# A change to a kernel

A Trainium2 kernel in raw Bass. Each change is traced through the code before it is run; then its result is given, and at the end why.

## The inputs

From the reference program:

~~~python
D_MODEL = 1024
BATCH = 1
SEQ = 1024
DEPTH = 2
DEC_BATCH = 8
DEC_SEQ = 1
PAST_LEN = 256
PAGE_SIZE = 128
MLSTM_HEADS = 4
MLSTM_DV = D_MODEL // 2 // MLSTM_HEADS
MLSTM_DK = MLSTM_DV // 2
MLSTM_CHUNK = 128
FOX_HEADS = 8
FOX_DH = D_MODEL // 2 // FOX_HEADS
Q_BLOCK = 128
RWKV_DH = 64
RWKV_HEADS = D_MODEL // RWKV_DH
RWKV_DECAY_RANK = 64
RWKV_A_RANK = 64
RWKV_G_RANK = 128
FFN_HIDDEN = -(-8 * D_MODEL // (3 * 256)) * 256
EPS = 1e-6
GN_EPS = 64e-5
IN_SIZES = (MLSTM_HEADS * MLSTM_DK, MLSTM_HEADS * MLSTM_DK, MLSTM_HEADS * MLSTM_DV, MLSTM_HEADS * MLSTM_DV,
            MLSTM_HEADS, MLSTM_HEADS, FOX_HEADS * FOX_DH, FOX_HEADS * FOX_DH, FOX_HEADS * FOX_DH, FOX_HEADS)
IN_COLS = sum(IN_SIZES)
MIX_WIDTH = MLSTM_HEADS * MLSTM_DV + FOX_HEADS * FOX_DH
kernel_name = 'mlstm_fox_rwkv7_hybrid_step'
~~~

The reference program's inputs, by name, type and shape:

~~~text
x_prompt: float32 [1, 1024, 1024]
x_sample: float32 [8, 1, 1024]
cache_fox_k: float32 [1, 20, 128, 8, 64]
cache_fox_v: float32 [1, 20, 128, 8, 64]
cache_fox_lf: float32 [1, 20, 128, 8]
state_mlstm_c: float32 [1, 8, 4, 64, 128]
state_mlstm_n: float32 [1, 8, 4, 64]
state_mlstm_m: float32 [1, 8, 4]
state_rwkv_s: float32 [1, 8, 16, 64, 64]
state_rwkv_shift: float32 [1, 8, 1024]
page_table: int32 [8, 2]
norm_g: float32 [2, 4, 1024]
hyb_w_in: float32 [1, 1024, 3088]
mlstm_i_bias: float32 [1, 4]
mlstm_f_bias: float32 [1, 4]
mlstm_out_g: float32 [1, 512]
fox_f_bias: float32 [1, 8]
hyb_w_out: float32 [1, 1024, 1024]
rwkv_mix: float32 [1, 6, 1024]
rwkv_w_r: float32 [1, 1024, 1024]
rwkv_w_k: float32 [1, 1024, 1024]
rwkv_w_v: float32 [1, 1024, 1024]
rwkv_w_o: float32 [1, 1024, 1024]
rwkv_w0: float32 [1, 1024]
rwkv_w1: float32 [1, 1024, 64]
rwkv_w2: float32 [1, 64, 1024]
rwkv_a0: float32 [1, 1024]
rwkv_a1: float32 [1, 1024, 64]
rwkv_a2: float32 [1, 64, 1024]
rwkv_g1: float32 [1, 1024, 128]
rwkv_g2: float32 [1, 128, 1024]
rwkv_k_k: float32 [1, 1024]
rwkv_k_a: float32 [1, 1024]
rwkv_r_k: float32 [1, 16, 64]
rwkv_ln_w: float32 [1, 1024]
rwkv_ln_b: float32 [1, 1024]
ffn_w_gate: float32 [2, 1024, 2816]
ffn_w_up: float32 [2, 1024, 2816]
ffn_w_down: float32 [2, 2816, 1024]
~~~

## The kernel

This version passes the check below. Parts that the changes do not touch are left out, as marked.

~~~python
import math
from contextlib import ExitStack
import numpy as np
import concourse.bass as bass
from concourse import mybir
F32 = mybir.dt.float32
F32R = mybir.dt.float32r
I32 = mybir.dt.int32
ALU = mybir.AluOpType
ACT = mybir.ActivationFunctionType
AX = mybir.AxisListType
P = 128
D = 1024
TP = 1024
NS = 8
T = TP + NS
KT = D // P
NCH = 3
CH = T // NCH
NT = TP // P
# ... lines 21 to 28 left out
FH, DH = 8, 64
# ... lines 30 to 32 left out
START = 1
LN2 = math.log(2.0)
class Steps:
    def __init__(self, sem, names):
        self.sem, self.names = sem, list(names)
    def __getitem__(self, name):
        return self.names.index(name) + 1
    def of(self, name, n):
        return n * len(self.names) + self[name]
    def chain(self, eng, ins, name, n=None):
        ins.then_inc(self.sem, 1)
        eng.wait_ge(self.sem, (self[name] if n is None else self.of(name, n)) + START)
class Order:
    def __init__(self, sem, names, ahead, first, end, items):
        self.sem, self.value, self.done = sem, {}, 0
# ... lines 48 to 53 left out
    def turn(self, name, n):
        self.done += 1
        assert self.value[name, n] == self.done, (name, n)
        return 1
def decoder_step(nc, io):
    with ExitStack() as ctx:
# ... lines 60 to 68 left out
        def sem(name):
            sems.append(ctx.enter_context(nc.semaphore(name)))
            return sems[-1]
# ... lines 72 to 76 left out
        ident = sb("ident", [P, P])
# ... lines 78 to 90 left out
        def at(region, name, shape, offset, dt=F32):
            n = 4 * int(np.prod(shape[1:]))
            assert offset % 32 == 0 and offset + n <= SIZE[region], (name, offset, n, SIZE[region])
            return nc.alloc_sbuf_tensor_at(name, shape, dt, offset=base[region] + offset)
# ... lines 95 to 108 left out
        ROW = T * 4
# ... lines 110 to 121 left out
        PS = ctx.enter_context(nc.psum_tensor("PS", [P, 8, 512], F32))
        def chunks(ap):
# ... lines 124 to 126 left out
        proj = dram("proj", [24 * P, T])
# ... lines 128 to 182 left out
        def load_x_sync(sp):
# ... lines 184 to 187 left out
            for name, shape in (("norm_g", "l i (k p) -> (l i k) p"), ("rwkv_mix", "o i (k p) -> (o i k) p"),
# ... lines 189 to 191 left out
                src = io[name].rearrange(shape or "o (k p) -> (o k) p", **({"h": 2} if "h d" in shape else {"p": P}))
# ... lines 193 to 212 left out
        def x_copy(eng_copy, half, t):
            src = PS[:, half, :].rearrange("p (k n) -> p k n", k=4)
# ... lines 215 to 287 left out
        def load_w(sp, u, k, src, dst=None):
# ... lines 289 to 318 left out
        def load_pairs(sp, name, pairs, w, c0=0, k_off=0):
# ... lines 320 to 323 left out
        def store_scalar(act, name, pairs, dst, row0, s0, func=ACT.Copy, k_off=0):
# ... lines 325 to 345 left out
        def ffn_sync(sp, l):
# ... lines 347 to 349 left out
            def body(g, n):
                with sp.Fori(0, n) as i:
                    load_w(sp, 0, g * 8 + (i + k0), wg[:, :, bass.ds(g * (HG * P) + i * P, P)])
                    load_w(sp, 1, g * 8 + (i + k1), wu[:, :, bass.ds(g * (HG * P) + i * P, P)])
                with sp.Fori(0, KT // 2) as i:
                    for u, k in ((0, k0), (1, k1)):
                        load_w(sp, u, g * 8 + (i + (k + n)), wd[:, bass.ds(g * HG, n), bass.ds(i * (2 * P) + P * u, P)])
            ffn_groups(sp, body)
        def ffn_gpsimd(pool, l):
            k0, k1 = plan[f"ffn{l}"]
            def body(g, n):
                for count, kts, off in ((n, KT, 0), (KT // 2, n, n)):
                    with pool.Fori(0, count) as i:
                        for u, k in ((0, k0), (1, k1)):
                            split_w(pool, u, g * 8 + (i + (k + off)), kts, g * 16 + (2 * i + (k0 + k1 + 2 * off + u + 1)))
            ffn_groups(pool, body)
        def ffn_tensor(pe, l, r):
            k0, k1 = plan[f"ffn{l}"]
            def body(g, n):
                with pe.Fori(0, n) as i:
                    for u, k in ((0, k0), (1, k1)):
                        tile_products(pe, u, g * 8 + (i + k), act_hi, act_lo, KT, act_ready, KT * r)
                with pe.Fori(0, KT // 2) as i:
                    for u, k in ((0, k0), (1, k1)):
                        tile_products(pe, u, g * 8 + (i + (k + n)), hid_hi, hid_lo, n, hid_ready, g * HG + l * HT)
            ffn_groups(pe, body)
        def ffn_scalar(act, l):
            k0, k1 = plan[f"ffn{l}"]
            h0 = l * HT
            def body(g, n):
                with act.Fori(0, n) as i:
                    act.wait_ge(psum_full[0], g * 8 + (i + (k0 + 1)) + START)
                    act.wait_ge(hid_ready, g * HG + (i + h0) + START)
                    nc.scalar.activation(chunks(sg[:, :]), banks(0), ACT.Silu).then_inc(psum_free[0], 1)
                    act.wait_ge(psum_free[1], g * 8 + (i + (k1 + 1)) + START)
                    nc.scalar.copy(hid_hi[:, bass.ds(i, 1), :], hf[:, 0:1, :]).then_inc(hid_hi_ready, 1)
            ffn_groups(act, body)
        def ffn_vector(dve, l, m):
# ... lines 388 to 392 left out
            def body(g, n):
                with dve.Fori(0, n) as i:
                    dve.wait_ge(psum_free[0], g * 8 + (i + (k0 + 1)) + START)
                    dve.wait_ge(psum_full[1], g * 8 + (i + (k1 + 1)) + START)
                    nc.vector.tensor_tensor(chunks(hf[:, 0, :]), banks(1), chunks(sg[:, :]), ALU.mult).then_inc(psum_free[1], 1)
                    dve.wait_ge(hid_hi_ready, g * HG + (i + (h0 + 1)) + START)
                    nc.vector.tensor_tensor(hid_lo[:, bass.ds(i, 1), :], hf[:, 0:1, :],
                                            hid_hi[:, bass.ds(i, 1), :].bitcast(F32), ALU.subtract).then_inc(hid_ready, 1)
                with dve.Fori(0, KT // 2) as i:
                    for u, k in ((0, k0), (1, k1)):
                        dve.wait_ge(psum_full[u], g * 8 + (i + (k + n + 1)) + START)
                        tile = oT[:, bass.ds(2 * i + u, 1), :].rearrange("p o (c n) -> p (o c) n", c=NCH)
                        nc.vector.tensor_tensor(tile, banks(u), tile, ALU.add).then_inc(psum_free[u], 1)
            ffn_groups(dve, body)
        mix = dram("mix", [D, T])
        mrow = dram("mrow", [2, MH, TP])
        frow = dram("frow", [FH, TP])
        lfs = dram("lfs", [2, MH, NS])
        g_ig, g_lf, g_ff, g_t0, g_t1, g_b, g_M, g_wi = (
# ... lines 412 to 414 left out
        fresh = at("o", "fresh", [FH, TP], 7168)
        mask_st = at("o", "mask_st", [P, P], 11264)
        mask_ts = at("o", "mask_ts", [P, P], 11776)
# ... lines 418 to 424 left out
        GV = Steps(sem("gv"), "fresh minit lf lff F starts b g".split()
# ... lines 426 to 446 left out
        def gates_gpsimd(pool):
# ... lines 448 to 452 left out
            pool.memset(mask_ts[:, :], 0.0).then_inc(gp, 1)
# ... lines 454 to 460 left out
        def gates_cols_tensor(pe):
            pe.wait_ge(GA.sem, GA["em"] + START)
            pe.wait_ge(GV.sem, GV["bM"] + START)
# ... lines 464 to 469 left out
            nc.tensor.transpose(PS[0:NS, 2, P:P + FH], g_ff[:, TP:T], ident[0:FH, 0:FH]).then_inc(cols_full, 1)
        def gates_scalar(act):
            row = lambda ap: ap.rearrange("p (c n) -> p c n", c=NCH)
# ... lines 473 to 476 left out
            nc.scalar.copy(row(g_ff[:, :]), PS[64:64 + FH, 0:3, 0:CH]).then_inc(psum_free[0], 1)
# ... lines 478 to 483 left out
        def gates_exp_scalar(act):
            act.wait_ge(gp, 1 + START)
            act.wait_ge(GV.sem, GV["bM"] + START)
            nc.scalar.activation(g_wi[0:MH, 0:TP], g_wi[0:MH, 0:TP], ACT.Exp).then_inc(GA.sem, 1)
            nc.scalar.activation(pack[32:32 + MH, :], g_t0[0:MH, 0:TP], ACT.Exp).then_inc(GA.sem, 1)
            nc.scalar.activation(pack[64:64 + MH, :], g_b[0:MH, 0:TP], ACT.Exp, scale=-1.0).then_inc(GA.sem, 1)
        def gates_vector(dve):
            by_chunk = lambda ap: ap.rearrange("p (c n) -> p c n", c=NT)
            last = lambda ap, c: ap[0:MH, P * c + P - 1:P * c + P]
            dve.wait_ge(xt_full[0], NT + 1 + START)
            GV.chain(dve, nc.vector.memset(fresh[:, :], 1.0), "fresh")
            GV.chain(dve, nc.vector.memset(m_in[:, :], 0.0), "minit")
            dve.wait_ge(GA.sem, GA["fln"] + START)
# ... lines 497 to 503 stand in the diff
            GV.chain(dve, nc.vector.tensor_tensor(pack[0:MH, :], g_ig[0:MH, 0:TP], g_b[0:MH, 0:TP], ALU.subtract), "g")
            for c in range(NT):
                s = slice(P * c, P * c + P)
                GV.chain(dve, nc.vector.tensor_tensor_scan(g_M[0:MH, s], pack[0:MH, s], pack[0:MH, s], m_in[:, c:c + 1], ALU.max, ALU.max), f"M{c}")
                GV.chain(dve, nc.vector.tensor_tensor(m_in[:, c + 1:c + 2], last(g_b, c), last(g_M, c), ALU.add), f"m{c}")
            M3 = by_chunk(g_M[0:MH, 0:TP])
            m3 = m_in[:, 0:NT].rearrange("p (c o) -> p c o", o=1).broadcast_to([MH, NT, P])
            GV.chain(dve, nc.vector.tensor_tensor(by_chunk(g_wi[0:MH, 0:TP]), m3, M3, ALU.subtract), "wi")
            GV.chain(dve, nc.vector.tensor_tensor(by_chunk(g_t0[0:MH, 0:TP]), by_chunk(pack[0:MH, :]),
                                                  M3[:, :, P - 1:P].broadcast_to([MH, NT, P]), ALU.subtract), "wk")
            GV.chain(dve, nc.vector.tensor_tensor(g_b[0:MH, 0:TP], g_b[0:MH, 0:TP], g_M[0:MH, 0:TP], ALU.add), "bM")
        def gates_cols_vector(dve):
# ... lines 516 to 518 left out
            nc.vector.tensor_copy(lf_tok[:, :, :], PS[:, 2, 0:NT * FH].rearrange("p (c h) -> p c h", h=FH)).then_inc(cols_done, 1)
            nc.vector.tensor_copy(lf_sam[:, :], PS[0:NS, 2, P:P + FH]).then_inc(cols_done, 1)
# ... lines 521 to 524 left out
        AV = DV + 1
# ... lines 526 to 538 left out
        MT = Steps(sem("ml_pe"), "tr st kv num ht".split())
        MA = Steps(sem("ml_act"), "va e num sq abs ln rs".split())
        MV = Steps(sem("ml_dve"), "kw zg se".split() + [f"c{c}" for c in range(NT)] + "den r r2 ss t fac hn out".split())
        MP = Steps(sem("ml_pool"), "z qw".split())
# ... lines 543 to 548 left out
        def mlstm_sync(sp):
# ... lines 550 to 552 left out
            def body(n, e, i):
                sp.wait_ge(MV.sem, (i * (2 * len(MV.names)) + (e - 1) * len(MV.names) if e == 1 else i * (2 * len(MV.names))) + START)
                src = lambda row, p: proj[bass.ds(n * p + row, p), :]
                sp.dma_start(ml_q[e][:, :], src(0, DK)).then_inc(ml_in[e], 16)
                sp.dma_start(ml_k[e][:, :], src(256, DK)).then_inc(ml_in[e], 16)
                sp.dma_start(ml_v[e][:, :], src(512, P)).then_inc(ml_in[e], 16)
                sp.dma_start(ml_o[e][:, :], src(1024, P)).then_inc(ml_in[e], 16)
                sp.dma_start(ml_M[e][:, :], mrow[0, bass.ds(n, 1), :].broadcast_to([P, TP])).then_inc(ml_in[e], 16)
                sp.dma_start(ml_wi[e][:, :], mrow[1, bass.ds(n, 1), :].broadcast_to([DK, TP])).then_inc(ml_in[e], 16)
# ... lines 562 to 567 left out
        def mlstm_tensor(pe):
            pe.wait_ge(cols_done, 3 + START)
            def body(n, e, i):
# ... lines 571 to 597 left out
        def mlstm_scalar(act):
            def body(n, e, i):
# ... lines 600 to 611 left out
                nc.scalar.activation(ml_ln[:, :], ml_t[:, :], ACT.Ln, bias=EPS_C, scale=1.0 / DV).then_inc(MA.sem, 1)
                act.wait_ge(MA.sem, MA.of("ln", n) + START)
                nc.scalar.activation(ml_rs[:, :], ml_ln[:, :], ACT.Exp, scale=-0.5).then_inc(MA.sem, 1)
                mlstm_store_scalar(act, n, e, i)
            heads_of(act, body)
        def mlstm_gpsimd(pool):
            def body(n, e, i):
                pool.wait_ge(ml_in[e], i * 96 + 96 + START)
                pool.wait_ge(MV.sem, n * len(MV.names) + START)
                by = lambda ap: ap.rearrange("p (c n) -> p c n", c=NT)
                nc.gpsimd.tensor_tensor(ml_e[:, :, :], by(ml_M[e][:, :]), mask_st[:, :].rearrange("p (o n) -> p o n", o=1).broadcast_to([P, NT, P]),
                                        ALU.add).then_inc(MP.sem, 1)
                nc.gpsimd.tensor_tensor(ml_qw[:, :], ml_q[e][:, 0:TP], ml_wi[e][:, :], ALU.mult).then_inc(MP.sem, 1)
# ... lines 625 to 628 left out
        def mlstm_vector(dve):
# ... lines 630 to 633 left out
            def body(n, e, i):
                N = len(MV.names)
                dve.wait_ge(MT.sem, MT.of("tr", n) + START)
                nc.vector.scalar_tensor_tensor(ml_kw[:, :, :], PS[:, 0, :].rearrange("p (c k) -> p c k", c=NT), DK ** -0.5,
                                               column(32, n).broadcast_to([P, NT, DK]), ALU.mult, ALU.mult).then_inc(MV.sem, 1)
                dve.wait_ge(MP.sem, MP.of("z", n) + START)
                nc.vector.tensor_tensor(ml_e[:, :, :], ml_e[:, :, :], column(0, n).broadcast_to([P, NT, P]), ALU.subtract).then_inc(MV.sem, 1)
# ... lines 641 to 646 left out
                for c in range(NT):
                    dst = ml_c[:, c + 1, 0:AV]
                    if c:
                        dve.wait_ge(MV.sem, MV.of(f"c{c - 1}", n) + START)
                    nc.vector.scalar_tensor_tensor(dst, ml_c[:, c, 0:AV], ml_wi[e][:, P * c + P - 1:P * c + P], bank3(c)[0:DK],
                                                   ALU.mult, ALU.add).then_inc(MV.sem, 1)
# ... lines 653 to 655 left out
                MV.chain(dve, nc.vector.reciprocal(ml_r[:, :], ml_den[:, :]), "r", n)
                MV.chain(dve, nc.vector.tensor_tensor(ml_r2[:, :], ml_r[:, :], ml_r[:, :], ALU.mult), "r2", n)
                MV.chain(dve, nc.vector.tensor_reduce(ml_ss[:, :], ml_sq[:, :, :], AX.X, ALU.add), "ss", n)
# ... lines 659 to 661 left out
                MV.chain(dve, nc.vector.tensor_tensor(ml_hn[:, :, :], ml_num[:, :, 0:DV],
                                                      ml_fac[:, :].rearrange("p (c o) -> p c o", o=1).broadcast_to([P, NT, DV]), ALU.mult), "hn", n)
                dve.wait_ge(MT.sem, MT.of("ht", n) + START)
                out_g = vecs[:, bass.ds(n + VEC["mlstm_out_g"], 1)]
# ... lines 666 to 838 stand in the diff
            def put(name, shape, dt=F32):
                a = off[0]
                off[0] += (4 * int(np.prod(shape[1:])) + 31) // 32 * 32
                places[name] = (region, a)
# ... lines 843 to 845 left out
        BF = NS * FH
# ... lines 847 to 888 left out
        EP = Steps(sem("d_pool"), "z1 z2 tri s1 s2 g1 g2".split())
        ET = Steps(sem("d_pe"), "turn rep bias st pt pv sum hm".split())
        EA = Steps(sem("d_act"), "tm rep winter wintra em exp pt of0 of1 sq ln rs".split())
# ... lines 892 to 898 stand in the diff
            sp.dma_start(d_fm[:, :, :], proj.rearrange("(k p) t -> p k t", p=P)[:, :, TP:T]).then_inc(d_fm_in, 16)
            sp.dma_start(d_C[:, :, :], io["state_mlstm_c"][0].rearrange("b h (r d) v -> (b h r) d v", r=R4)).then_inc(d_state_in, 16)
            sp.dma_start(d_n4[:, :], io["state_mlstm_n"][0].rearrange("b h (r d) -> (b h r) d", r=R4)).then_inc(d_state_in, 16)
# ... lines 902 to 915 left out
            for b in range(NS):
                if b >= 2:
                    sp.wait_ge(d_kq_done, 2 * b - 2 + START)
                sp.dma_start(d_qb[b % 2][:, :], sam[b:b + 1, 1536:2048].broadcast_to([P, FH * DH])).then_inc(d_q_in[b % 2], 16)
                for p in range(NPAGES):
# ... lines 921 to 924 left out
                    sp.dma_start(d_k[i % 2][:, :], io["cache_fox_k"][0, bass.ds(page, 1)].rearrange("o t h d -> (o t) (h d)")).then_inc(d_k_in[i % 2], 16)
                    sp.dma_start(d_v[:, i, :], io["cache_fox_v"][0, bass.ds(page, 1)].rearrange("o t h d -> (o t) (h d)")).then_inc(d_v_in, 16)
                    sp.dma_start(d_lf[:, p, FH * b:FH * b + FH], io["cache_fox_lf"][0, bass.ds(page, 1)].rearrange("o t h -> (o t) h")).then_inc(d_lf_in, 16)
# ... lines 928 to 935 left out
            sp.dma_start(mix[512:1024, TP:T].rearrange("(j p) t -> p j t", p=P), d_of[:, :, :]).then_inc(d_out, 16)
            sp.wait_ge(EV.sem, EV["hm3"] + START)
            sp.dma_start(io["s_mlstm_m"][0].rearrange("b (h o) -> (b h) o", o=1), d_sum[:, DV + 2:DV + 3], allow_slow_non_contiguous=True).then_inc(d_out, 16)
            sp.dma_start(mix[0:512, TP:T].rearrange("(j p) t -> p j t", p=P), d_hm[:, :, :]).then_inc(d_out, 16)
# ... lines 940 to 946 stand in the diff
                                              base=-1, pattern=[[-1, P]], channel_multiplier=1), "tri")
            for name, base, m in (("s1", 0, 1), ("s2", R4 - 1, -1)):
                EP.chain(pool, pool.affine_select(out=d_spread[:, :], in_=d_spread[:, :], compare_op=ALU.is_ge, fill=0.0,
                                                  base=base, pattern=[[m, P]], channel_multiplier=-m * R4), name)
            for name, base, m in (("g1", 0, 1), ("g2", R4 - 1, -1)):
# ... lines 952 to 958 stand in the diff
            mm.then_inc(ET.sem, 1)
            pe.wait_ge(EP.sem, EP["g2"] + START)
            pe.wait_ge(d_rows_in, 16 * (2 + 2 * MH) + START)
# ... lines 962 to 965 left out
            nc.tensor.matmul(PS[:, 7, BF:2 * BF], ones[0:FH, :], d_ld[:, :, :].rearrange("p b h -> p (b h)"), start=False, stop=True)
            nc.tensor.matmul(PS[:, 7, 0:BF], d_tri[:, :], d_lf[:, 0, :], start=True, stop=False)
            nc.tensor.matmul(PS[:, 7, 0:BF], ones[:, :], d_lf[:, 1, :], start=False, stop=False)
            nc.tensor.matmul(PS[:, 7, 0:BF], ones[0:FH, :], d_ld[:, :, :].rearrange("p b h -> p (b h)"), start=False, stop=True).then_inc(ET.sem, 1)
            pe.wait_ge(EV.sem, EV["bias"] + START)
# ... lines 971 to 993 left out
            nc.tensor.transpose(PS[:, 4, 0:BH], d_hn[:, :], ident[0:BH, 0:BH]).then_inc(ET.sem, 1)
# ... lines 995 to 998 left out
            act.wait_ge(ET.sem, ET["turn"] + START)
# ... lines 1000 to 1057 left out
            dve.wait_ge(ET.sem, ET["bias"] + START)
# ... lines 1059 to 1072 left out
            dve.wait_ge(ET.sem, ET["sum"] + START)
# ... lines 1074 to 1102 left out
        RW = {n: i * D for i, n in enumerate("rkvsag")}
# ... lines 1104 to 1110 left out
        LORA = {"w": ("rwkv_w1", "rwkv_w2", 64, ACT.Tanh, "s"), "a": ("rwkv_a1", "rwkv_a2", 64, ACT.Copy, "a"),
# ... lines 1112 to 1185 left out
        def mixes_scalar(act):
            stores = S0
            for n, (m, _) in enumerate(MIXES):
# ... lines 1189 to 1197 left out
                _, _, rank, func, out = LORA[m]
# ... lines 1199 to 1207 left out
                for j in range(KT):
# ... lines 1209 to 1211 left out
                    dst = chunks(stage[:, u, :])
# ... lines 1213 to 1233 left out
        GH = 2 * GP
# ... lines 1235 to 1296 left out
        def scan_sync(sp):
            sp.wait_ge(SC["region"], 1 + START)
            tile = lambda ap: ap.rearrange("(q p) t -> p q t", p=P)
            for k in range(-4, ITEMS + 1):
                n, o = k + 4, k - 1
                if n < ITEMS:
                    c, g = item(n)
                    part = lambda name: tile(rw[RW[name] + W4 * g:RW[name] + W4 * g + W4, P * c:P * c + P])
# ... lines 1305 to 1330 left out
        def scan_gpsimd(pool):
# ... lines 1332 to 1353 left out
            for k in range(-2, ITEMS + 1):
# ... lines 1355 to 1389 left out
                    tt(q_o[:, o % 2, :, :], q_y[:, :, :], f_f[:, o % 4, :, :], ALU.mult).then_inc(BG.sem, BG.turn("be", o))
                    pool.wait_ge(BG.sem, BG.of("be", o))
                    tt(q_o[:, o % 2, :, :], q_o[:, o % 2, :, :], f_e[:, o % 4, :, :], ALU.add).then_inc(BG.sem, BG.turn("o", o))
                if 0 <= i < ITEMS:
# ... lines 1394 to 1396 left out
                    spread = lambda w, blocks: i_X[:, i % 2, w, :, :].rearrange("p h (r t) -> p h r t", r=1).broadcast_to([P, GH, blocks, 32])
# ... lines 1398 to 1410 left out
        def scan_tensor(pe):
            mm = nc.tensor.matmul
            def turn(src):
                for q in range(GP):
                    ins = nc.tensor.transpose(PS[:, 4, P * q:P * q + P], src[:, q, :], ident[:, :])
                return ins
            def sums(mask, src, b):
                return mm(PS[:, b, :], mask[:, :], wide(src), start=True, stop=True)
            def scores(b, left, right):
                for q in range(GP):
                    for e in range(2):
                        ins = mm(PS[:, b + e, P * q:P * q + P], left[half(e), q, :], right[half(e), q, :], start=True, stop=True)
                return ins
# ... lines 1424 to 1573 left out
                    pe.wait_ge(BG.sem, BG.of("R", s))
# ... lines 1575 to 1632 left out
                        act.wait_ge(BG.sem, BG.of("R", s - 1))
# ... lines 1634 to 1695 left out
                        act.wait_ge(BG.sem, BG.of("be", o))
# ... lines 1697 to 1700 left out
                        act.wait_ge(BG.sem, BG.of("be", s - 4))
# ... lines 1702 to 1881 left out
        def rwd_vector(dve):
# ... lines 1883 to 1886 left out
            R = e_rows
# ... lines 1888 to 1945 left out
        def _(sp):
# ... lines 1947 to 1969 left out
        def _(pool):
# ... lines 1971 to 1986 left out
        def _(pe):
# ... lines 1988 to 2015 left out
        def _(act):
# ... lines 2017 to 2049 left out
        def _(dve):
# ... lines 2051 to 2092 left out
def kernel(**inputs):
# ... lines 2094 to 2098 left out
    arrays, io = {}, {}
    for name in _INS:
        a = _np.ascontiguousarray(inputs[name])
        arrays[f"in_{name}_dram"] = a
        io[name] = nc.dram_tensor(f"in_{name}_dram", a.shape, _mybir.dt.from_np(a.dtype), kind="ExternalInput").ap()
    for i, (name, shape) in enumerate(_OUTS):
        io[name] = nc.dram_tensor(f"out_{i}_dram", shape, _mybir.dt.float32, kind="ExternalOutput").ap()
# ... lines 2106 to 2108 left out
~~~

## The check

Each version is built for the chip and then run in the instruction-level simulator with its race detector on. The run must end, and the outputs must be finite and agree with the reference within bounds. A version can fail by a data race, a semaphore race, a deadlock, NaN or inf, wrong values, a read of memory that it has not written, or a refusal by the build. The simulator fills memory that was never written with NaN and refuses most reads of bytes that still belong to an earlier tile. The race detector takes semaphore waits and drains, with what follows from them, as order. Queue order serves between TensorE's matmuls and transposes, except in the row-tile case below; on another engine it does not order a compute instruction's write after an earlier compute instruction's read, whatever the distance. It also counts as data races, when nothing orders them, two engines on one PSUM bank and 32-partition quadrant, reads included; two matmuls from different row tiles of one tiling mode into one bank and quadrant; and two Pool instructions in which different Q7 cores both read or both write the same 16 partitions, the cores being counted from each operand's start partition. A wait on an engine's compute instruction covers its earlier compute instructions. Most reads of SBUF or PSUM bytes last written under another tensor's name are refused, padding included.

## Change 1, to the kernel above

~~~diff
--- before.py
+++ after.py
@@ -497,7 +497,7 @@
             GV.chain(dve, nc.vector.scalar_tensor_tensor(g_lf[0:MH, :], g_t0[0:MH, :], 0.0, g_t1[0:MH, :], ALU.min, ALU.subtract), "lf")
             dve.wait_ge(GA.sem, GA["xln"] + START)
             GV.chain(dve, nc.vector.scalar_tensor_tensor(g_ff[:, :], g_ff[:, :], 0.0, g_M[:, :], ALU.min, ALU.subtract), "lff")
-            GV.chain(dve, nc.vector.tensor_tensor_scan(g_t1[:, 0:TP], fresh[:, :], g_ff[:, 0:TP], 0.0, ALU.mult, ALU.subtract), "F")
+            GV.chain(dve, nc.vector.tensor_tensor_scan(g_t1[:, 0:TP], fresh[:, :], g_ff[:, 0:TP], 0.0, ALU.mult, ALU.add), "F")
             GV.chain(dve, nc.vector.memset(by_chunk(fresh[:, :])[:, :, 0:1], 0.0), "starts")
             GV.chain(dve, nc.vector.tensor_tensor_scan(g_b[0:MH, 0:TP], fresh[0:MH, :], g_lf[0:MH, 0:TP], 0.0, ALU.mult, ALU.add), "b")
             dve.wait_ge(gp, 1 + START)
@@ -666,173 +666,259 @@
                 nc.vector.scalar_tensor_tensor(ml_out[:, :].rearrange("p (b n) -> p b n", b=2), PS[:, 3:5, :], out_g,
                                                ml_o[e][:, 0:TP].rearrange("p (b n) -> p b n", b=2), ALU.mult, ALU.mult).then_inc(MV.sem, 1)
             heads_of(dve, body)
-        FB = 3 * ROW + 4096
-        fx_q, fx_k, fx_v, fx_F = ([at("hl", f"{n}{e}", [p, w], e * FB + off) for e in range(2)] for n, p, w, off in (
-            ("fx_q", DH, T, 0), ("fx_k", DH, T, ROW), ("fx_v", DH, T, 2 * ROW), ("fx_F", P, TP, 3 * ROW)))
-        fx_s = [at("hl", f"fx_s{e}", [P, TP], 2 * FB + 4096 * e) for e in range(2)]
-        fx_p = [at("hl", f"fx_p{e}", [P, TP], 2 * FB + 8192 + 4096 * e) for e in range(2)]
-        fx_pt = [at("o", f"fx_pt{e}", [P, NT, P], 12608 + 4096 * e) for e in range(2)]
-        fx_Fd = at("o", "fx_Fd", [P, NT, P], 20800)
-        fx_qs = at("o", "fx_qs", [DH, TP], 24896)
-        fx_on = at("s", "fx_on", [P, NT, DH], 0)
-        fx_vt = at("s", "fx_vt", [P, NT, DH], 2048)
-        fx_kt = at("s", "fx_kt", [P, NT, DH], 4096)
-        fx_of = at("s", "fx_of", [DH, TP], 6144)
-        fx_mx = at("s", "fx_mx", [P, 2, NT], 10240)
-        fx_nm, fx_rs, fx_ri = (at("s", n, [P, NT], 10304 + 32 * i) for i, n in enumerate(("fx_nm", "fx_rs", "fx_ri")))
+        FP = FH // 2
+        FSTEPS = FP * NT
+        fx_in_q, fx_in_k, fx_in_v = ([at("hl", f"fx_{n}{x}", [P, TP], 4096 * (2 * i + x)) for x in range(2)] for i, n in enumerate("qkv"))
+        fx_F = [at("hl", f"fx_F{x}", [P, 2, TP], 24576 + 8192 * x) for x in range(2)]
+        fx_x = [at("hl", f"fx_x{x}", [P, 2, TP], 40960 + 8192 * x) for x in range(2)]
+        fx_qs = [at("hl", "fx_qs0", [P, TP], 57344), at("s", "fx_qs1", [P, TP], 0)]
+        fx_kt = [at("hl", "fx_kt0", [P, NT, P], 61440), at("s", "fx_kt1", [P, NT, P], 4096)]
+        fx_vt = [at("s", f"fx_vt{x}", [P, NT, P], 8192 + 4096 * x) for x in range(2)]
+        fx_o = [at("s", "fx_o0", [P, TP], 16384), at("h", "fx_o1", [P, TP], 3 * ROW)]
+        fx_Fd = [at("o", f"fx_Fd{x}", [P, 2, NT, P], 12608 + 8192 * x) for x in range(2)]
+        fx_rb = at("o", "fx_rb", [P, 512], 28992)
+        fx_pt = [at("h", f"fx_pt{x}", [P, 2, NT, P], 3 * ROW + 4096 + 8192 * x) for x in range(2)]
+        fx_part, fx_min, fx_sum, fx_inv = (at("h", f"fx_{n}", [P, FSTEPS, 2], 256 * i) for i, n in enumerate("part min sum inv".split()))
         fx_in = [sem("fx_in0"), sem("fx_in1")]
-        FQ, FT, FV, FO = sem("fx_scores"), sem("fx_turned"), sem("fx_pv"), sem("fx_out_turned")
-        fx_kv_turned = sem("fx_kv_turned")
-        fx_kv_kept = sem("fx_kv_kept")
-        fx_scaled, fx_prob = sem("fx_scaled"), sem("fx_prob")
-        fx_part, fx_max, fx_neg = sem("fx_part"), sem("fx_max"), sem("fx_neg")
-        fx_ptk = sem("fx_ptk")
-        fx_inv, fx_norm = sem("fx_inv"), sem("fx_norm")
-        fx_diag = sem("fx_diag")
-        fx_kept = sem("fx_kept")
-        fx_stored, fx_turn = sem("fx_stored"), sem("fx_turn")
-        def fox_heads(eng, body):
-            with eng.Fori(0, FH // 2) as i:
-                for e in range(2):
-                    body(2 * i + e, e, i)
+        fx_kv_out, fx_stored = [sem("fx_kv_out0"), sem("fx_kv_out1")], sem("fx_stored")
+        f_half = lambda e: slice(DH * e, DH * e + DH)
+        def turn_chunks(j):
+            b = j % NT
+            return [(e, c, min(4, b + 1 - c)) for c in range(0, b + 1, 4) for e in range(2)]
+        on_dve = lambda e, c: e == 1 and c == 0
+        turn_name = lambda j, e, c: f"T{j}.{e}.{c}"
+        KV_PARTS = [(n, h) for n in "vk" for h in range(2)]
+        def fox_tensor_names(j):
+            b, p = j % NT, j // NT
+            names = [f"Q{j + 1}"] if j + 1 < FSTEPS else []
+            chunks = turn_chunks(j) if j < FSTEPS else []
+            names += [turn_name(j, e, c) for e, c, _ in chunks[0:2]]
+            names += [f"PV{j - 1}"] if j else []
+            names += [turn_name(j, e, c) for e, c, _ in chunks[2:4]]
+            names += [f"R{(j - 1) // 4}"] if j and j % 4 == 0 else []
+            if b in (1, 2) and p + 1 < FP:
+                names += [f"{n}{p + 1}.{h}" for n, h in KV_PARTS if n == "vk"[b - 1]]
+            return names
+        def fox_scalar_names(j):
+            b, p = j % NT, j // NT
+            chunks = turn_chunks(j) if j < FSTEPS else []
+            names = [turn_name(j, e, c) for e, c, _ in chunks[0:1]]
+            names += [f"E{j + 1}.{e}" for e in range(2)] if j + 1 < FSTEPS else []
+            names += [turn_name(j, e, c) for e, c, _ in chunks[2:4]]
+            names += [f"R{(j - 1) // 4}"] if j and j % 4 == 0 else []
+            if b in (1, 2) and p + 1 < FP:
+                names += [f"{n}{p + 1}.{h}" for n, h in KV_PARTS if n == "vk"[b - 1]]
+            return names
+        def fox_vector_names(j):
+            chunks = turn_chunks(j) if j < FSTEPS else []
+            names = [f"{m}{j + 1}.{e}" for e in range(2) for m in (["part", "min"] if (j + 1) % NT else ["min"])] if j + 1 < FSTEPS else []
+            names += [turn_name(j, e, c) for e, c, _ in chunks[1:2]]
+            names += [f"inv{j}"] if j < FSTEPS else []
+            names += [f"o{(j - 1) // 4}"] if j and j % 4 == 0 else []
+            return names
+        first_kv = [f"{n}0.{h}" for n, h in KV_PARTS]
+        FT = Steps(sem("fx_pe"), first_kv + ["Q0"] + [x for j in range(FSTEPS + 1) for x in fox_tensor_names(j)])
+        FA = Steps(sem("fx_act"), first_kv + ["E0.0", "E0.1"] + [x for j in range(FSTEPS + 1) for x in fox_scalar_names(j)])
+        FV = Steps(sem("fx_dve"), ["min0.0", "min0.1"] + [x for j in range(FSTEPS + 1) for x in fox_vector_names(j)])
+        FG = Steps(sem("fx_pool"), [f"{n}{p}" for p in range(FP) for n in ("qs", "Fa", "Fb")])
+        ring = [n for n in FT.names if n[0] in "vkTR"]
+        def ring_bank(name):
+            return 4 + ring.index(name) % 2
+        def ring_free(eng, name):
+            r = ring.index(name)
+            if r >= 2:
+                owner = FV if ring[r - 2] in FV.names else FA
+                eng.wait_ge(owner.sem, owner[ring[r - 2]] + START)
         def fox_sync(sp):
             sp.wait_ge(ml_stored, 48 * MH + START)
             sp.wait_ge(stored[0], 16 * plan["out0"][0] - 16 + START)
-            def body(n, e, i):
-                sp.wait_ge(fx_norm, ((i * 2 + e) * NT - (NT if e else 0) if e else i * (2 * NT)) + START)
-                src = lambda row: proj[bass.ds(n * DH + row, DH), :]
-                sp.dma_start(fx_q[e][:, :], src(1536)).then_inc(fx_in[e], 16)
-                sp.dma_start(fx_k[e][:, :], src(2048)).then_inc(fx_in[e], 16)
-                sp.dma_start(fx_v[e][:, :], src(2560)).then_inc(fx_in[e], 16)
-                sp.dma_start(fx_F[e][:, :], frow[bass.ds(n, 1), :].broadcast_to([P, TP])).then_inc(fx_in[e], 16)
-            fox_heads(sp, body)
-        def fox_end(sp):
-            sp.wait_ge(fx_stored, 48 * FH + START)
+            for p in range(FP + 2):
+                x = p % 2
+                if p < FP:
+                    if p >= 2:
+                        sp.wait_ge(FV.sem, FV[f"min{NT * (p - 2) + NT - 1}.1"] + START)
+                        sp.wait_ge(FG.sem, FG[f"Fb{p - 2}"] + START)
+                    for dst, row in ((fx_in_q, 1536), (fx_in_k, 2048), (fx_in_v, 2560)):
+                        sp.dma_start(dst[x][:, :], proj[row + P * p:row + P * p + P, 0:TP]).then_inc(fx_in[x], 16)
+                    for e in range(2):
+                        sp.dma_start(fx_F[x][:, e, :], frow[2 * p + e:2 * p + e + 1, :].broadcast_to([P, TP])).then_inc(fx_in[x], 16)
+                if p >= 2:
+                    sp.wait_ge(FV.sem, FV[f"o{2 * (p - 2) + 1}"] + START)
+                    sp.dma_start(mix[512 + P * (p - 2):512 + P * (p - 2) + P, 0:TP], fx_o[x][:, :]).then_inc(fx_stored, 16)
         def fox_gpsimd(pool):
-            def body(n, e, i):
-                pool.wait_ge(fx_in[e], i * 64 + 64 + START)
-                pool.wait_ge(fx_max, n * NT + START)
-                nc.gpsimd.tensor_tensor(fx_Fd[:, :, :], fx_F[e][:, :].rearrange("p (c n) -> p c n", c=NT),
-                                        mask_ts[:, :].rearrange("p (o n) -> p o n", o=1).broadcast_to([P, NT, P]), ALU.add).then_inc(fx_diag, 1)
-            fox_heads(pool, body)
+            for p in range(FP):
+                x = p % 2
+                pool.wait_ge(fx_in[x], 80 * (p // 2 + 1) + START)
+                if p >= 2:
+                    pool.wait_ge(FT.sem, FT[f"Q{NT * (p - 2) + NT - 1}"] + START)
+                    pool.wait_ge(FV.sem, FV[f"min{NT * (p - 2) + NT - 1}.1"] + START)
+                nc.gpsimd.tensor_scalar(fx_qs[x][:, :], fx_in_q[x][:, :], -DH ** -0.5, None, ALU.mult).then_inc(FG.sem, 1)
+                for e in range(2):
+                    nc.gpsimd.tensor_tensor(fx_Fd[x][:, e, :, :], fx_F[x][:, e, :].rearrange("p (c n) -> p c n", c=NT),
+                                            mask_ts[:, :].rearrange("p (o n) -> p o n", o=1).broadcast_to([P, NT, P]), ALU.subtract).then_inc(FG.sem, 1)
         def fox_tensor(pe):
+            mm = nc.tensor.matmul
             pe.wait_ge(MV.sem, MV.of("out", MH - 1) + START)
-            def scores(n, e, b):
-                j = b % 2
-                w = P * (b + 1)
-                if b >= 2:
-                    pe.wait_ge(fx_max, n * NT + (b - 1) + START)
-                else:
-                    pe.wait_ge(fx_max, n * NT + START)
-                for x in range(0, w, 512):
-                    m = min(512, w - x)
-                    mm = nc.tensor.matmul(PS[:, 2 * j + x // 512, 0:m], fx_qs[:, P * b:P * b + P], fx_k[e][:, x:x + m], start=True, stop=True)
-                mm.then_inc(FQ, 1)
-            def weights(n, b):
-                pe.wait_ge(fx_prob, n * NT + (b + 1) + START)
-                pe.wait_ge(fx_ptk, n * NT + b + START)
+            def turn_kv(p, n, h):
+                ring_free(pe, f"{n}{p}.{h}")
+                src = (fx_in_v if n == "v" else fx_in_k)[p % 2]
+                for i in range(4):
+                    ins = nc.tensor.transpose(PS[:, ring_bank(f"{n}{p}.{h}"), P * i:P * i + P], src[:, 512 * h + P * i:512 * h + P * i + P], ident[:, :])
+                ins.then_inc(FT.sem, 1)
+            def scores(j):
+                p, b = j // NT, j % NT
+                x, w = p % 2, P * (b + 1)
+                if b == 0:
+                    pe.wait_ge(fx_in[x], 80 * (p // 2 + 1) + START)
+                    pe.wait_ge(FG.sem, FG[f"qs{p}"] + START)
+                if j:
+                    pe.wait_ge(FV.sem, FV[f"min{j - 1}.1"] + START)
+                for c in range(0, w, 512):
+                    n = min(512, w - c)
+                    for e in range(2):
+                        ins = mm(PS[:, 2 * e + c // 512, 0:n], fx_qs[x][f_half(e), P * b:P * b + P], fx_in_k[x][f_half(e), c:c + n], start=True, stop=True)
+                ins.then_inc(FT.sem, 1)
+            def turn(j, e, c, n):
+                name = turn_name(j, e, c)
+                pe.wait_ge(FA.sem, FA[f"E{j}.{e}"] + START)
+                ring_free(pe, name)
+                for i in range(n):
+                    ins = nc.tensor.transpose(PS[:, ring_bank(name), P * i:P * i + P], fx_x[j % 2][:, e, P * (c + i):P * (c + i) + P], ident[:, :])
+                ins.then_inc(FT.sem, 1)
+            def product(j):
+                p, b = j // NT, j % NT
+                for e, c, _ in turn_chunks(j)[-2:]:
+                    owner = FV if on_dve(e, c) else FA
+                    pe.wait_ge(owner.sem, owner[turn_name(j, e, c)] + START)
+                if b >= 4:
+                    pe.wait_ge(FV.sem, FV[turn_name(j, 1, 0)] + START)
+                if b == 0:
+                    pe.wait_ge(FA.sem, FA[f"v{p}.1"] + START)
+                if b % 4 == 0 and p:
+                    pe.wait_ge(FV.sem, FV[f"o{2 * (p - 1) + b // 4}"] + START)
                 for c in range(b + 1):
-                    mm = nc.tensor.transpose(PS[:, 4 + c // 4, P * (c % 4):P * (c % 4) + P], fx_p[b % 2][:, P * c:P * c + P], ident[:, :])
-                mm.then_inc(FT, 1)
-            def product(n, b):
-                pe.wait_ge(fx_ptk, n * NT + (b + 1) + START)
-                pe.wait_ge(fx_norm, n * NT + b + START)
-                for c in range(b + 1):
-                    mm = nc.tensor.matmul(PS[:, 6, 0:DH], fx_pt[b % 2][:, c, :], fx_vt[:, c, :], start=(c == 0), stop=(c == b))
-                mm.then_inc(FV, 1)
-            def body(n, e, i):
-                pe.wait_ge(fx_in[e], i * 64 + 64 + START)
-                pe.wait_ge(fx_kept, n + START)
-                for r, src in enumerate((fx_v[e], fx_k[e])):
-                    if r:
-                        pe.wait_ge(fx_kv_kept, n * 2 + 1 + START)
-                    pe.sem_inc(fx_turn, 1)
-                    for c in range(NT):
-                        mm = nc.tensor.transpose(PS[:, 7, DH * c:DH * c + DH], src[:, P * c:P * c + P], ident[0:DH, 0:DH])
-                    mm.then_inc(fx_kv_turned, 1)
-                pe.wait_ge(fx_scaled, n + 1 + START)
-                pe.wait_ge(fx_kv_kept, n * 2 + 2 + START)
-                scores(n, e, 0)
-                for b in range(NT):
-                    if b + 1 < NT:
-                        scores(n, e, b + 1)
-                    weights(n, b)
-                    product(n, b)
-                pe.wait_ge(fx_norm, n * NT + NT + START)
-                pe.sem_inc(fx_turn, 1)
-                for c in range(NT):
-                    mm = nc.tensor.transpose(PS[0:DH, 6 + c // 4, P * (c % 4):P * (c % 4) + P], fx_on[:, c, :], ident[:, :])
-                mm.then_inc(FO, 1)
-            fox_heads(pe, body)
+                    for e in range(2):
+                        ins = mm(PS[f_half(e), 6 + b // 4, P * (b % 4):P * (b % 4) + P], fx_vt[p % 2][:, c, f_half(e)], fx_pt[j % 2][:, e, c, :],
+                                 start=(c == 0), stop=(c == b), skip_group_check=True)
+                ins.then_inc(FT.sem, 1)
+            def spread(i):
+                ring_free(pe, f"R{i}")
+                pe.wait_ge(FV.sem, FV[f"inv{4 * i + 3}"] + START)
+                for b in range(4):
+                    for e in range(2):
+                        ins = mm(PS[f_half(e), ring_bank(f"R{i}"), P * b:P * b + P], fx_inv[:, 4 * i + b, e:e + 1].broadcast_to([P, DH]), ident[:, :],
+                                 start=True, stop=True)
+                ins.then_inc(FT.sem, 1)
+            pe.wait_ge(fx_in[0], 80 + START)
+            for n, h in KV_PARTS:
+                turn_kv(0, n, h)
+            scores(0)
+            for j in range(FSTEPS + 1):
+                p, b = j // NT, j % NT
+                if j + 1 < FSTEPS:
+                    scores(j + 1)
+                chunks = turn_chunks(j) if j < FSTEPS else []
+                for e, c, n in chunks[0:2]:
+                    turn(j, e, c, n)
+                if j:
+                    product(j - 1)
+                for e, c, n in chunks[2:4]:
+                    turn(j, e, c, n)
+                if j and j % 4 == 0:
+                    spread((j - 1) // 4)
+                if b in (1, 2) and p + 1 < FP:
+                    if b == 1:
+                        pe.wait_ge(fx_in[(p + 1) % 2], 80 * ((p + 1) // 2 + 1) + START)
+                    for h in range(2):
+                        turn_kv(p + 1, "vk"[b - 1], h)
         def fox_scalar(act):
-            def body(n, e, i):
-                act.wait_ge(fx_in[e], i * 64 + 64 + START)
-                act.wait_ge(FQ, n * NT + START)
-                nc.scalar.mul(fx_qs[:, :], fx_q[e][:, 0:TP], DH ** -0.5).then_inc(fx_scaled, 1)
-                act.wait_ge(FV, n * NT + START)
-                act.wait_ge(fx_stored, n * 48 + START)
-                for r, dst in enumerate((fx_vt, fx_kt)):
-                    act.wait_ge(fx_kv_turned, n * 2 + (r + 1) + START)
-                    nc.scalar.copy(dst[:, :, :].rearrange("p c d -> p (c d)"), PS[:, 7, :]).then_inc(fx_kv_kept, 1)
-                for r, (src, name) in enumerate(((fx_vt, "p_fox_v"), (fx_kt, "p_fox_k"))):
-                    act.wait_ge(fx_kv_kept, n * 2 + 2 + START)
-                    act.dma_start(io[name][0, 0, :, bass.ds(n, 1), :].rearrange("(c p) o d -> p c (o d)", p=P), src[:, :, :]).then_inc(fx_stored, 16)
-                for b in range(NT):
-                    act.wait_ge(fx_neg, n * NT + (b + 1) + START)
-                    act.wait_ge(FT, (n * NT + b - 1 if b >= 1 else n * NT) + START)
-                    nc.scalar.activation(fx_p[b % 2][:, 0:P * (b + 1)], fx_s[b % 2][:, 0:P * (b + 1)], ACT.Exp,
-                                         bias=fx_nm[:, b:b + 1], accum_out=fx_rs[:, b:b + 1]).then_inc(fx_prob, 1)
-                act.wait_ge(FO, n + 1 + START)
-                nc.scalar.copy(fx_of[:, :].rearrange("p (b n) -> p b n", b=2), PS[0:DH, 6:8, :]).then_inc(fx_kept, 1)
-                act.wait_ge(fx_kept, n + 1 + START)
-                act.dma_start(mix[bass.ds(n * DH + 512, DH), 0:TP], fx_of[:, :]).then_inc(fx_stored, 16)
-            fox_heads(act, body)
+            def keep_kv(p, n, h):
+                name = f"{n}{p}.{h}"
+                dst = (fx_vt if n == "v" else fx_kt)[p % 2]
+                if p >= 2:
+                    act.wait_ge(fx_kv_out[p % 2], 32 * (p // 2) + START)
+                    act.wait_ge(FT.sem, FT[f"PV{NT * (p - 2) + NT - 1}"] + START)
+                act.wait_ge(FT.sem, FT[name] + START)
+                nc.scalar.copy(dst[:, 4 * h:4 * h + 4, :].rearrange("p c d -> p (c d)"), PS[:, ring_bank(name), :]).then_inc(FA.sem, 1)
+                if h:
+                    act.wait_ge(FA.sem, FA[name] + START)
+                    act.dma_start(io["p_fox_v" if n == "v" else "p_fox_k"][0, 0, :, 2 * p:2 * p + 2, :].rearrange("(c t) h d -> t c (h d)", t=P),
+                                  dst[:, :, :]).then_inc(fx_kv_out[p % 2], 16)
+            def prob(j, e):
+                b = j % NT
+                x = fx_x[j % 2][:, e, 0:P * (b + 1)]
+                act.wait_ge(FV.sem, FV[f"min{j}.{e}"] + START)
+                nc.scalar.activation(x, x, ACT.Exp, bias=fx_min[:, j, e:e + 1], scale=-1.0, accum_out=fx_sum[:, j, e:e + 1]).then_inc(FA.sem, 1)
+            def keep_turned(j, e, c, n):
+                name = turn_name(j, e, c)
+                if j >= 2:
+                    act.wait_ge(FT.sem, FT[f"PV{j - 2}"] + START)
+                act.wait_ge(FT.sem, FT[name] + START)
+                nc.scalar.copy(fx_pt[j % 2][:, e, c:c + n, :].rearrange("p c n -> p (c n)"), PS[:, ring_bank(name), 0:P * n]).then_inc(FA.sem, 1)
+            for n, h in KV_PARTS:
+                keep_kv(0, n, h)
+            for e in range(2):
+                prob(0, e)
+            for j in range(FSTEPS + 1):
+                p, b = j // NT, j % NT
+                chunks = turn_chunks(j) if j < FSTEPS else []
+                for e, c, n in chunks[0:1]:
+                    keep_turned(j, e, c, n)
+                if j + 1 < FSTEPS:
+                    for e in range(2):
+                        prob(j + 1, e)
+                for e, c, n in chunks[2:4]:
+                    keep_turned(j, e, c, n)
+                if j and j % 4 == 0:
+                    i = (j - 1) // 4
+                    if i:
+                        act.wait_ge(FV.sem, FV[f"o{i - 1}"] + START)
+                    act.wait_ge(FT.sem, FT[f"R{i}"] + START)
+                    nc.scalar.copy(fx_rb[:, :], PS[:, ring_bank(f"R{i}"), :]).then_inc(FA.sem, 1)
+                if b in (1, 2) and p + 1 < FP:
+                    for h in range(2):
+                        keep_kv(p + 1, "vk"[b - 1], h)
         def fox_vector(dve):
-            def soft(n, e, b):
-                j = b % 2
-                dve.wait_ge(FQ, n * NT + (b + 1) + START)
-                if b >= 1:
-                    dve.wait_ge(fx_prob, n * NT + b - 1 + START)
-                else:
-                    dve.wait_ge(fx_prob, n * NT + START)
-                both = PS[:, 2 * j:2 * j + 2, :].rearrange("p b n -> p (b n)")
-                dve.sem_inc(fx_turn, 1)
-                first = -3.0e38
+            reduce = nc.vector.tensor_tensor_reduce
+            def least(j, e):
+                p, b = j // NT, j % NT
+                x, w = p % 2, P * b
+                both = PS[:, 2 * e:2 * e + 2, :].rearrange("p b n -> p (b n)")
+                out = fx_x[j % 2][:, e, :]
+                dve.wait_ge(FT.sem, FT[f"Q{j}"] + START)
+                if j >= 2:
+                    dve.wait_ge(FT.sem, FT[turn_name(j - 2, *turn_chunks(j - 2)[-1][0:2])] + START)
+                if b == 0:
+                    dve.wait_ge(FG.sem, FG[f"Fb{p}"] + START)
+                first = 3.0e38
                 if b:
-                    nc.vector.tensor_tensor_reduce(fx_s[j][:, 0:P * b], both[:, 0:P * b], fx_F[e][:, 0:P * b], 1.0, -3.0e38,
-                                                   ALU.add, ALU.max, fx_mx[:, 0, b:b + 1]).then_inc(fx_part, 1)
-                    dve.wait_ge(fx_part, n * (NT - 1) + b + START)
-                    dve.sem_inc(fx_turn, 1)
-                    first = fx_mx[:, 0, b:b + 1]
-                nc.vector.tensor_tensor_reduce(fx_s[j][:, P * b:P * b + P], both[:, P * b:P * b + P], fx_Fd[:, b, :], 1.0, first,
-                                               ALU.add, ALU.max, fx_mx[:, 1, b:b + 1]).then_inc(fx_max, 1)
-                dve.wait_ge(fx_max, n * NT + (b + 1) + START)
-                nc.vector.tensor_scalar(fx_nm[:, b:b + 1], fx_mx[:, 1, b:b + 1], -1.0, None, ALU.mult).then_inc(fx_neg, 1)
-            def turned(n, b):
-                dve.wait_ge(FT, n * NT + (b + 1) + START)
-                dve.wait_ge(FV, (n * NT + b - 1 if b >= 1 else n * NT) + START)
-                k = min(4, b + 1)
-                m = b + 1 - k
-                if m:
-                    nc.vector.tensor_copy(fx_pt[b % 2][:, 0:4, :].rearrange("p c n -> p (c n)"), PS[:, 4, :])
-                    nc.vector.tensor_copy(fx_pt[b % 2][:, 4:4 + m, :].rearrange("p c n -> p (c n)"), PS[:, 5, 0:P * m]).then_inc(fx_ptk, 1)
-                else:
-                    nc.vector.tensor_copy(fx_pt[b % 2][:, 0:k, :].rearrange("p c n -> p (c n)"), PS[:, 4, 0:P * k]).then_inc(fx_ptk, 1)
-            def out(n, b):
-                nc.vector.reciprocal(fx_ri[:, b:b + 1], fx_rs[:, b:b + 1]).then_inc(fx_inv, 1)
-                dve.wait_ge(fx_inv, n * NT + (b + 1) + START)
-                dve.wait_ge(FV, n * NT + (b + 1) + START)
-                nc.vector.tensor_scalar(fx_on[:, b, :], PS[:, 6, 0:DH], fx_ri[:, b:b + 1], None, ALU.mult).then_inc(fx_norm, 1)
-            def body(n, e, i):
-                dve.wait_ge(fx_diag, n + 1 + START)
-                dve.wait_ge(FO, n + START)
-                soft(n, e, 0)
-                for b in range(NT):
-                    if b + 1 < NT:
-                        soft(n, e, b + 1)
-                    turned(n, b)
-                    out(n, b)
-            fox_heads(dve, body)
+                    reduce(out[:, 0:w], both[:, 0:w], fx_F[x][:, e, 0:w], 1.0, 3.0e38, ALU.add, ALU.min, fx_part[:, j, e:e + 1]).then_inc(FV.sem, 1)
+                    dve.wait_ge(FV.sem, FV[f"part{j}.{e}"] + START)
+                    first = fx_part[:, j, e:e + 1]
+                reduce(out[:, w:w + P], both[:, w:w + P], fx_Fd[x][:, e, b, :], 1.0, first, ALU.add, ALU.min, fx_min[:, j, e:e + 1]).then_inc(FV.sem, 1)
+            for e in range(2):
+                least(0, e)
+            for j in range(FSTEPS + 1):
+                if j + 1 < FSTEPS:
+                    for e in range(2):
+                        least(j + 1, e)
+                if j < FSTEPS:
+                    e, c, n = turn_chunks(j)[1]
+                    name = turn_name(j, e, c)
+                    if j >= 2:
+                        dve.wait_ge(FT.sem, FT[f"PV{j - 2}"] + START)
+                    dve.wait_ge(FT.sem, FT[name] + START)
+                    nc.vector.tensor_copy(fx_pt[j % 2][:, e, c:c + n, :].rearrange("p c n -> p (c n)"), PS[:, ring_bank(name), 0:P * n]).then_inc(FV.sem, 1)
+                    dve.wait_ge(FA.sem, FA[f"E{j}.1"] + START)
+                    nc.vector.reciprocal(fx_inv[:, j, :], fx_sum[:, j, :]).then_inc(FV.sem, 1)
+                if j and j % 4 == 0:
+                    i = (j - 1) // 4
+                    p, h = i // 2, i % 2
+                    dve.wait_ge(FA.sem, FA[f"R{i}"] + START)
+                    dve.wait_ge(FT.sem, FT[f"PV{j - 1}"] + START)
+                    if p >= 2 and h == 0:
+                        dve.wait_ge(fx_stored, 16 * (p - 1) + START)
+                    nc.vector.tensor_tensor(fx_o[p % 2][:, 512 * h:512 * h + 512], PS[:, 6 + h, :], fx_rb[:, :], ALU.mult).then_inc(FV.sem, 1)
         places = {}
         def packer(region, start=0):
             off = [start]
@@ -892,7 +978,9 @@
         EV = Steps(sem("d_dve"), ("lfm m di da kw nt n ct c cq cs nq ns e4 m4 qk self ld bias st self8 max neg inv pr "
                                   "w0 w1 w2 w3 dsum dneg dabs dmax dinv h hn hm0 hm1 hm2 hm3").split())
         def dec0_sync(sp):
-            sp.wait_ge(fx_stored, 48 * FH + START)
+            sp.wait_ge(fx_stored, 16 * FP + START)
+            for x in range(2):
+                sp.wait_ge(fx_kv_out[x], 32 * FP // 2 + START)
             sp.wait_ge(stored[0], 16 * (plan["out0"][0] - 1) + START)
             sp.wait_ge(stored[1], 16 * plan["out0"][1] + START)
             sp.wait_ge(rows_out, 128 + START)
@@ -940,7 +1028,9 @@
         def dec0_end(sp):
             sp.wait_ge(d_out, 16 * 7 + START)
         def dec0_gpsimd(pool):
-            pool.wait_ge(fx_stored, 48 * FH + START)
+            pool.wait_ge(fx_stored, 16 * FP + START)
+            for x in range(2):
+                pool.wait_ge(fx_kv_out[x], 32 * FP // 2 + START)
             EP.chain(pool, pool.memset(d_spread[:, :], 1.0), "z1")
             EP.chain(pool, pool.memset(d_gather[:, :], 1.0), "z2")
             EP.chain(pool, pool.affine_select(out=d_tri[:, :], in_=ones[:, :], compare_op=ALU.is_ge, fill=0.0,
@@ -952,7 +1042,7 @@
                 EP.chain(pool, pool.affine_select(out=d_gather[:, :], in_=d_gather[:, :], compare_op=ALU.is_ge, fill=0.0,
                                                   base=base, pattern=[[-m * R4, BH]], channel_multiplier=m), name)
         def dec0_tensor(pe):
-            pe.wait_ge(fx_kept, FH + START)
+            pe.wait_ge(FV.sem, len(FV.names) + START)
             pe.wait_ge(d_fm_in, 16 + START)
             for k in range(24):
                 mm = nc.tensor.transpose(PS[0:NS, k // 4, P * (k % 4):P * (k % 4) + P], d_fm[:, k, :], ident[:, :])
~~~

### Trace

1. The diff, hunk by hunk.
   - Gates: the "F" scan goes from `ALU.subtract` to `ALU.add`, so `g_t1` and `frow` flip sign.
   - Fox: the per-head dynamic loop becomes an unrolled loop over 4 head pairs × 8 query blocks, FSTEPS = 32. There are new buffers in regions hl, s, h and o. PSUM banks 0-3 hold scores, 4-5 form a ring, 6-7 hold products. Counters are FT, FA, FV, FG; DMA semaphores are `fx_in[2]`, `fx_kv_out[2]` and one `fx_stored`. `fox_end` is removed.
   - dec0_sync and dec0_gpsimd wait for `fx_stored` 64 and each `fx_kv_out` 64.
   - dec0_tensor waits for all FV steps instead of `fx_kept`.

2. Do the signs agree? `fx_qs` is scaled by `-DH ** -0.5`, so PSUM holds -qk. Adding cumulative F gives x = -(qk - F). `ALU.min` finds the row minimum, and Exp with scale -1 and bias min gives exp(min - x). `fx_Fd` subtracts the additive mask, so masked entries become large and exp gives 0. The old version added -F and took max. The algebra matches.

3. Do the counter names follow issue order?
   - PE: v0.0, v0.1, k0.0, k0.1, Q0. Then each j does Q(j+1), turns 0:2, PV(j-1), turns 2:4, R, kv. `fox_tensor_names` lists the same order.
   - ACT at j: first turned chunk, E(j+1) twice, chunks 2:4, R, kv; this matches.
   - DVE at j: part/min of j+1 for each e (only min when (j+1)%8 is 0), chunk 1, inv, o; this matches.
   - j = 32 has no chunks and gives PV31, R7, o7. Totals are about 184, 152 and 192.

4. Is there a cycle? At j = 4, PE issues Q5 after min4.1, then T4.0.0 and T4.1.0, PV3, T4.0.4 and T4.1.4. T4.0.4 needs the ACT copy of T4.0.0, which is ACT's first job at j = 4. T4.1.4 needs DVE's copy of T4.1.0, which follows least(5), and that needs Q5, already issued. R0 needs T4.0.4 copied, which follows E5, and that needs min5. DVE's o0 then needs ACT's R0. At j = 1, v1.0 needs T1.0.0 kept and v1.1 needs T1.1.0 kept. At j = 9, PV8 needs o0, which DVE issued at j = 4. Nothing circular appears.

5. PSUM. Scores for e = 0 use rows 0-63 into banks 0-1; e = 1 uses rows 64-127 into banks 2-3, so different row tiles never meet in a bank. `scores(j+1)` waits for `min{j}.1`, behind every DVE read of banks 0-3. Products use K = 128 with outputs on partitions 0-63 or 64-127, which are column tiles in separate quadrants. The start at c = 0 clears only bits; finished blocks keep their data, and each half is its own quadrant pair. Bank 6 is rewritten after `o{2(p-1)}` and bank 7 after `o{2(p-1)+1}`. Ring entry r waits for the copy of r-2, the same bank, with the owner chosen by name. Clean.

6. SBUF reuse. `fx_x[j%2]` is rewritten after the last turn of j-2. `fx_pt[j%2]` is rewritten after PV(j-2). `fx_rb` waits for o(i-1). `fx_Fd` and `fx_qs` for pair 2 wait for min7.1 and Q7. Input loads for pair 2 wait for min7.1 and Fb0; turn_kv of pair 0 precedes Q0 on PE. Product reads at b >= 4 wait for both last ACT chunks and for DVE's T.1.0. `fx_vt[0]` is rewritten after PV7 and `fx_kv_out[0]` >= 32, the full sum of both pair 0 stores, with nothing else yet issued on it. These close.

7. Extents. hl ends at 61440 + 4096 = 65536. The o region ends at 28992 + 2048 = 31040. s ends at 20480. h ends at 3·4128 + 4096 + 16384 = 32864. The region sizes are in left-out lines, so no total can be formed. Whether any left-out line calls `fox_end` is likewise not visible.

8. New operands. `fx_inv[...].broadcast_to([P, DH])` is a stationary operand with step 0, and its product with the identity gives inv[n] on 64 output partitions, as intended. The GpSimd `tensor_scalar` and `tensor_tensor` touch only SBUF. The DVE product takes one PSUM and one SBUF input. `fx_sum`, `fx_min` and `fx_part` are each written before their reads.

9. `fx_in[x]` takes 80 per pair, and the next 80 on the same x is issued only after users of the first have gone past. What of `fx_stored`, a single semaphore for all pair stores? Sync at p = 2 waits for o1 and stores pair 0, +16. At p = 3 it waits for o3 and stores pair 1, +16 on the same semaphore. No wait on `fx_stored` stands between the two issues; the intervening waits are min15.1, Fb1 and o3, none of which depends on store 0's completion.

10. The reader is DVE at o4 (j = 20, p = 2, h = 0): `dve.wait_ge(fx_stored, 16 * (p - 1) + START)`, which is 16 + START. It means "store of pair 0 done", before `fx_o[0]` is overwritten. Does something hold store 1 back until this wait is over? Store 1 needs only o3, which DVE finished at j = 16. So both stores can be in flight at the wait. Per the Trainium skill's DMA page, completion is not FIFO per issuing engine, and with two DMAs in flight on one semaphore a threshold can be filled by the later one's engine completions. Increments from store 1 can meet the 16 while store 0 still reads `fx_o[0]`.

11. Could another wait before o4 cover store 0? o4 also waits for R4 and PV19. Those lead back through E, min and Q steps and to `fx_in[0]` for pair 2, whose loads were issued before store 0. None proves store 0 complete. Pair 3's loads follow store 0 on the queue, but being issued later on one queue gives no completion order. The same pattern recurs at o6: wait 32, while store 2, released by o5, may be in flight beside store 1.

12. The dec0 waits are full sums: `fx_stored` 64 = 4 × 16, and `fx_kv_out` 64 = 2 pairs × 32 each. dec0_tensor's wait for the last FV step follows R7 and PV31. These close.

13. Weighing: arithmetic, counters, ring and banks hold. The one open place is the `fx_stored` threshold at o4, which two unordered increments can meet. It exists on every schedule as missing order; the data race on `fx_o[0]` is its consequence. A semaphore race is the forecast. The remaining doubt is whether the detector orders two stores from one queue, plus the unseen region sizes.

Verdict before the run: it fails with a semaphore race (chance of passing: 30 in 100).

### Result

The version failed with a semaphore race.

~~~text
SemaphoreRace: DVE (I-18917) waits for semaphore $158 fx_stored >= 33, which can be met by SP (I-556) (incremented it to 33) and also by SP (I-558) (incremented it to 49): on hardware the wait may pass after either.
~~~

## Trying a fix

Step 10 found it: the DVE wait at o4 is `fx_stored >= 33`, 16 plus START. Store 0 (SP I-556) can meet it, and so can store 1 (I-558). One semaphore per `fx_o` buffer cures o4 and, from step 11, o6, while keeping both stores in flight.

~~~diff
--- before.py
+++ after.py
@@ -681,5 +681,5 @@
         fx_part, fx_min, fx_sum, fx_inv = (at("h", f"fx_{n}", [P, FSTEPS, 2], 256 * i) for i, n in enumerate("part min sum inv".split()))
         fx_in = [sem("fx_in0"), sem("fx_in1")]
-        fx_kv_out, fx_stored = [sem("fx_kv_out0"), sem("fx_kv_out1")], sem("fx_stored")
+        fx_kv_out, fx_stored = [sem("fx_kv_out0"), sem("fx_kv_out1")], [sem("fx_stored0"), sem("fx_stored1")]
         f_half = lambda e: slice(DH * e, DH * e + DH)
         def turn_chunks(j):
@@ -745,5 +745,5 @@
                 if p >= 2:
                     sp.wait_ge(FV.sem, FV[f"o{2 * (p - 2) + 1}"] + START)
-                    sp.dma_start(mix[512 + P * (p - 2):512 + P * (p - 2) + P, 0:TP], fx_o[x][:, :]).then_inc(fx_stored, 16)
+                    sp.dma_start(mix[512 + P * (p - 2):512 + P * (p - 2) + P, 0:TP], fx_o[x][:, :]).then_inc(fx_stored[x], 16)
         def fox_gpsimd(pool):
             for p in range(FP):
@@ -918,5 +918,5 @@
                     dve.wait_ge(FT.sem, FT[f"PV{j - 1}"] + START)
                     if p >= 2 and h == 0:
-                        dve.wait_ge(fx_stored, 16 * (p - 1) + START)
+                        dve.wait_ge(fx_stored[p % 2], 16 * (p // 2) + START)
                     nc.vector.tensor_tensor(fx_o[p % 2][:, 512 * h:512 * h + 512], PS[:, 6 + h, :], fx_rb[:, :], ALU.mult).then_inc(FV.sem, 1)
         places = {}
@@ -979,6 +979,6 @@
                                   "w0 w1 w2 w3 dsum dneg dabs dmax dinv h hn hm0 hm1 hm2 hm3").split())
         def dec0_sync(sp):
-            sp.wait_ge(fx_stored, 16 * FP + START)
             for x in range(2):
+                sp.wait_ge(fx_stored[x], 16 * FP // 2 + START)
                 sp.wait_ge(fx_kv_out[x], 32 * FP // 2 + START)
             sp.wait_ge(stored[0], 16 * (plan["out0"][0] - 1) + START)
@@ -1029,6 +1029,6 @@
             sp.wait_ge(d_out, 16 * 7 + START)
         def dec0_gpsimd(pool):
-            pool.wait_ge(fx_stored, 16 * FP + START)
             for x in range(2):
+                pool.wait_ge(fx_stored[x], 16 * FP // 2 + START)
                 pool.wait_ge(fx_kv_out[x], 32 * FP // 2 + START)
             EP.chain(pool, pool.memset(d_spread[:, :], 1.0), "z1")
~~~

At o4 only store 0 can have incremented `fx_stored[0]`, since store 2 waits for o5, which DVE issues after that wait. At o6 the same holds for store 1, with store 3 behind o7. Both decoder waits take the full sum of 32 on each semaphore. The patch adds one semaphore and assumes that no left-out line names `fx_stored`. The main risk is a second fault, such as reuse of a region, that the first one hid. Chance of passing: 80 in 100.

The patched version passed the check.

The run confirms the split of `fx_stored` as a whole; the patched version was not run on a chip. The patch cures the fault and gives up no overlap. The try's cause misplaces the message: "`fx_stored >= 33`, 16 plus START" is false for o4, whose wait is 17; 32 plus START is o6. So I-556 and I-558 are stores 1 and 2, not stores 0 and 1.

## Why change 1 failed

The named wait is the one at o6. In `dve.wait_ge(fx_stored, 16 * (p - 1) + START)`, p = 3 gives 32 + 1. All four pair stores raise the one semaphore: store 1 takes it from 17 to 33, store 2 from 33 to 49. SP issues store 1 after o3 and store 2 after o5, and DVE reaches o6 only later. Both may be in flight, so the wait does not prove that store 1 has finished reading `fx_o[1]`, which o6 overwrites.

Before the change, `act.wait_ge(fx_stored, n * 48 + START)` took the full sum of the DMAs issued so far, three per head, and ACT issued the next ones only after it.

Splitting by buffer restores that: both waits become 17. Store 2 is issued only after o5, past the o4 wait, and store 3 only after o7, past the o6 wait. A chip is exposed too: parts of `fx_o[1]` could be overwritten before being read (not run).

The trace in hindsight. The forecast of a semaphore race was right, and steps 9 to 11 led to it. Steps 10 and 13 put the fault at o4 and `fx_o[0]`; the run reports o6, which step 11 named as a recurrence. Likely the pair 3 loads cover store 0: they follow it on the queue, PE waits for them before o4, and on an engine that both use their increments land after its earlier writes. No load follows store 1. Step 11's "None proves store 0 complete" is therefore doubtful, and with it the race that steps 10 and 13 saw at o4. Its "being issued later on one queue gives no completion order" is too broad: within one ring, a later packet's write comes after an earlier packet's read, so a finished load also shows that the packets of store 0 before it on that ring have read `fx_o[0]`.

Step 10, "Store 1 needs only o3", holds in effect: SP also waits for min15.1 and Fb1, but DVE has passed both before o3. Step 6, "nothing else yet issued on it", speaks of `fx_vt[0]` and is true there. The k copy of pair 2 waits on the same semaphore after the v store has been issued, and ACT's earlier wait for 33 covers it. Step 7 rested on left-out region sizes; the patched version settles them and `fox_end`.

To carry over. When an unrolled, double-buffered store loop counts completions on one DMA semaphore, check at each partial threshold whether the next store may already be issued. If it may, the threshold does not prove which buffer is free, unless the next store's increments are ordered after the counted ones or another wait already proves the counted stores complete.
